# A change to a kernel

A Trainium2 kernel in Tile. Each change is traced through the code before it is run; then its result is given, and at the end why.

## The inputs

From the reference program:

~~~python
D_MODEL = 2048
BATCH = 1
SEQ = 512
DEPTH = 1
CHUNK = 64
D_MIX = D_MODEL
D_CONV = D_MIX // 2
CONV_GROUPS = 8
CONV_WIDTH = 3
D_GLA_V = D_MIX - D_CONV
GLA_HEADS = 4
GLA_DV = D_GLA_V // GLA_HEADS
GLA_DK = GLA_DV // 2
D_GLA_K = GLA_HEADS * GLA_DK
GATE_RANK = 16
GATE_NORMALIZER = 16.0
D_FF = 4 * D_MODEL
EPS = 1e-6
IN_SIZES = (D_CONV, D_CONV, D_CONV, D_GLA_K, D_GLA_K, D_GLA_V, D_GLA_V, GATE_RANK)
D_IN = sum(IN_SIZES)
kernel_name = "hymba_conv_gla_sqrelu_block"
_drawn_inputs = setup_inputs
def setup_inputs(seed: int = 0) -> dict:
    key = jax.random.key(seed)
    ks = jax.random.split(key, 14)
    f32 = jnp.float32
    nrm = lambda k, shape, s: jax.random.normal(k, shape, f32) * s
    gain = lambda k, shape: 1.0 + 0.02 * jax.random.normal(k, shape, f32)
    return {
        "x": jax.random.normal(ks[0], (BATCH, SEQ, D_MODEL), f32),
        "norm1_g": gain(ks[1], (DEPTH, D_MODEL)),
        "w_in": nrm(ks[2], (DEPTH, D_MODEL, D_IN), D_MODEL ** -0.5),
        "w_gate_up": nrm(ks[3], (DEPTH, GATE_RANK, D_GLA_K), GATE_RANK ** -0.5),
        "b_gate": nrm(ks[4], (DEPTH, D_GLA_K), 0.1),
        "conv_w": nrm(ks[5], (DEPTH, D_CONV, CONV_WIDTH), CONV_WIDTH ** -0.5),
        "conv_norm_g": gain(ks[6], (DEPTH, D_CONV)),
        "gla_norm_g": gain(ks[7], (DEPTH, GLA_DV)),
        "w_out": nrm(ks[8], (DEPTH, D_MIX, D_MODEL), D_MIX ** -0.5),
        "norm2_g": gain(ks[9], (DEPTH, D_MODEL)),
        "w_ff1": nrm(ks[10], (DEPTH, D_MODEL, D_FF), D_MODEL ** -0.5),
        "w_ff2": nrm(ks[11], (DEPTH, D_FF, D_MODEL), D_FF ** -0.5),
        "norm_f_g": gain(ks[12], (D_MODEL,)),
    }
def setup_inputs(seed=0):
    import zlib
    import numpy as np
    out = dict(_drawn_inputs(seed))
    spreads = {}
    factors = {'b_gate': 3.608,
     'conv_norm_g': 4.672,
     'gla_norm_g': 7.89,
     'norm2_g': 3.511,
     'norm_f_g': 2.913}
    for name, (base, spread) in spreads.items():
        noise = np.random.default_rng([zlib.crc32(name.encode()), seed]).standard_normal(out[name].shape)
        drawn = base * np.exp(spread * noise) if base else spread * noise
        out[name] = __import__('jax').numpy.asarray(drawn.astype(out[name].dtype))
    for name, factor in factors.items():
        out[name] = (out[name] * factor).astype(out[name].dtype)
    return out
~~~

## The kernel

This version passes the check below. Parts that the changes do not touch are left out, as marked.

~~~python
from contextlib import ExitStack, nullcontext
import concourse.bass as bass
import concourse.tile as tile
from concourse import mybir
from concourse.masks import make_identity
from concourse._compat import with_exitstack
F32 = mybir.dt.float32
F32R = mybir.dt.float32r
AF = mybir.ActivationFunctionType
ALU = mybir.AluOpType
PSUM = bass.MemoryType.PSUM
P = 128
SEQ = 512
D = 2048
NT = SEQ // P
KT = D // P
D_CONV = 1024
NG = 8
HEADS = 4
DK = 128
DV = 256
CHUNK = 64
NCHUNK = SEQ // CHUNK
RANK = 16
D_FF = 4 * D
EPS = 1e-6
UNIT = 1056
HALF = SEQ // 2
NPAIR = D_FF // (2 * P)
FORMS = (1, 5, 7, 3, 6, 2, 4)
RAWS = 4
ORDERS = ((1, 3, 2, 5, 7, 6, 4), (1, 6, 5, 3, 7, 2, 4))
NPRE = 2
# ... lines 34 to 38 left out
):
    nc = tc.nc
    V, S, T, G = nc.vector, nc.scalar, nc.tensor, nc.gpsimd
    const = ctx.enter_context(tc.tile_pool(name="const", bufs=1))
    act = ctx.enter_context(tc.tile_pool(name="act", bufs=1))
    wp = ctx.enter_context(tc.tile_pool(name="wp", bufs=2))
    front = ctx.enter_context(ExitStack())
    ps = front.enter_context(tc.tile_pool(name="ps", bufs=1, space=PSUM))
    def bank(name, tag="mm"):
        return ps.tile([P, 512], F32, name=name, tag=tag, bufs={"mm": 4, "aux": 2, "one": 2}[tag])
    def const_tile(name, shape, dt=F32):
        return const.tile(shape, dt, name=name, tag=name)
    last_cast = [None]
    def unit(src, n, name, pieces=1, before=None):
        raw = wp.tile([P, UNIT], F32, name=f"raw_{name}", tag="raw", bufs=RAWS)
        hi = wp.tile([P, UNIT], F32R, name=f"hi_{name}", tag="hi", bufs=3)
        lo = wp.tile([P, UNIT], F32R, name=f"lo_{name}", tag="lo", bufs=3)
        m = n // pieces
        for p in range(pieces):
            c = slice(p * m, (p + 1) * m)
            if before:
                before(p)
            nc.sync.dma_start(raw[:, c], src[:, c])
            last_cast[0] = S.copy(hi[:, c], raw[:, c])
            V.tensor_tensor(out=lo[:, c], in0=raw[:, c], in1=hi[:, c].bitcast(F32), op=ALU.subtract)
        return hi, lo
    def mm3(dst, l, r, start, stop):
        T.matmul(dst, l[0], r[0], start=start, stop=False)
        T.matmul(dst, l[0], r[1], start=False, stop=False)
        T.matmul(dst, l[1], r[0], start=False, stop=stop)
    def slot(name, i, shape):
        return act.tile(shape, F32R, name=name, tag=f"s{i}")
    pair_tiles = {}
    def parts(name, kt):
        if kt % 2 == 0 or (name, kt // 2) not in pair_tiles:
            pair_tiles[name, kt // 2] = [
                slot(f"{name}{p}_{kt // 2}", kt // 2 + 8 * n, [P, 2, SEQ]) for n, p in enumerate("hl")
            ]
        return [t[:, kt % 2, :] for t in pair_tiles[name, kt // 2]]
    def split_scaled(src, g, name, kt):
        hi, lo = parts(name, kt)
        S.activation(hi, src, AF.Copy, scale=g)
        V.scalar_tensor_tensor(out=lo, in0=src, scalar=g, in1=hi.bitcast(F32), op0=ALU.mult, op1=ALU.subtract)
        return hi, lo
    def split(src, name, kt, into=None):
        hi, lo = into or parts(name, kt)
        S.copy(hi, src)
        V.tensor_tensor(out=lo, in0=src, in1=hi.bitcast(F32), op=ALU.subtract)
        return hi, lo
    def rsqrt_of(dst, a, pool, name):
        t = pool.tile(list(a.shape), F32, name=f"t_{name}", tag=f"rs_t{a.shape[1]}", bufs=1)
# ... lines 90 to 100 left out
    def sum_parts(dst, w, hl):
        T.matmul(dst, w, hl[0], start=True, stop=False)
        T.matmul(dst, w, hl[1], start=False, stop=True)
    def mean_eps(a, ss, n):
        V.tensor_scalar(out=a, in0=ss, scalar1=1.0 / n, scalar2=EPS, op0=ALU.mult, op1=ALU.add)
# ... lines 106 to 139 left out
    def feature_major(wsrc, src, name, hook=None):
        b = bank(f"fm_{name}")
        for kt in range(KT):
            if kt % 8 == 0:
                h, l = unit(wsrc[:, kt * P : (kt + 8) * P], 1024, f"{name}_{kt}")
            c = slice(kt % 8 * P, (kt % 8 + 1) * P)
            mm3(b, (h[:, c], l[:, c]), src[kt], kt == 0, kt == KT - 1)
            if hook:
                hook(kt)
        return b
    def token_major(src, wsrc, w0, nunit, ncol, ktu, name, put, hook=None, before=None, ready=(), ahead=None):
        bs = [bank(f"tm_{name}{i}") for i in range(NT)]
        last = nunit * ktu - 1
        for j in range(nunit):
            if j < len(ready):
                h, l = ready[j]
            else:
                h, l = unit(wsrc[w0 + j], ktu * ncol, f"{name}_{j}", *((2, before) if before and j == 0 else ()))
            for i in range(NT):
                t = slice(i * P, (i + 1) * P)
# ... lines 160 to 170 left out
    def load_quarters(src, i0, n, name, order=(0, 1, 2, 3)):
        raws = [None] * 4
        for q in order:
            raw = wp.tile([P, UNIT], F32, name=f"raw_{name}{q}", tag="raw", bufs=RAWS)
            nc.sync.dma_start(raw[:, :n], src[i0 + q])
            raws[q] = raw[:, :n]
        return raws
    def split_w(src, n, name, own=None):
        if own is None:
            hi = wp.tile([P, UNIT], F32R, name=f"hi_{name}", tag="hi", bufs=3)
            lo = wp.tile([P, UNIT], F32R, name=f"lo_{name}", tag="lo", bufs=3)
        else:
            hi, lo = (own.tile([P, n], F32R, name=f"{e}_{name}", tag=f"own{e}") for e in ("hi", "lo"))
        S.copy(hi[:, :n], src)
        V.tensor_tensor(out=lo[:, :n], in0=src, in1=hi[:, :n].bitcast(F32), op=ALU.subtract)
        return hi, lo
    def plus(in0, in1, n, name, into=None):
        w = into
        if w is None:
            w = sums[-1].tile([P, 1024], F32, name=f"w_{name}", tag="w", bufs=2)[:, :n]
        V.tensor_tensor(out=w, in0=in0, in1=in1, op=ALU.add)
        return w
    def block_forms(src, i0, n, name, order=(0, 1, 2, 3)):
        b12, b11, b21, b22 = load_quarters(src, i0, n, name, order)
        w = {}
        def parts_of(f, own=None):
            if f in (5, 6) and 1 not in w:
                w[1] = plus(b11, b12, n, f"{name}5")
                w["early"] = f == 6
            if f == 6:
                w[3] = plus(w[1], b21, n, f"{name}6", None if w["early"] else w[1])
            if f == 4:
                w[4] = plus(w[3], b22, n, f"{name}4", w[3])
            if f == 7:
                w[7] = plus(b11, b21, n, f"{name}7")
            v = {1: b12, 3: b21, 2: b22, 5: w.get(1), 6: w.get(3), 4: w.get(4), 7: w.get(7)}[f]
            return split_w(v, n, f"{name}{f}", own)
        return parts_of
    keep = front.enter_context(ExitStack())
    kp = keep.enter_context(tc.tile_pool(name="kp", bufs=1))
    kk = kp.tile([P, NT, 512], F32, name="kk", tag="kk")
    alow = kp.tile([P, NT, RANK], F32, name="alow", tag="alow")
    ss1 = kp.tile([P, NT, 2], F32, name="ss1", tag="ss1")
    a1 = kp.tile([P, NT], F32, name="a1", tag="a1")
    r1sq = kp.tile([P, NT], F32, name="r1sq", tag="r1sq")
    def along_free(dst, col, factor, name, pool):
        b = bank(f"{name}_ps", "one")
        d = None
        for i in range(NT + 1):
            if i:
                T.matmul(b[:, (i - 1) * P : i * P], onesg, d, start=True, stop=True)
            if i < NT:
                d = pool.tile([P, P], F32, name=f"{name}_d{i}", tag="diag", bufs=1)
                V.tensor_scalar_mul(d, ident, col[:, i : i + 1])
                yield
        S.activation(dst, b, AF.Copy, scale=factor)
    v_keep = [tc.dram_tile([P, NT, DV], F32, name=f"v_keep{h}") for h in range(HEADS)]
# ... lines 228 to 235 left out
    def next_bank(name):
        tag = ("mm", "mm", "mm", "mm", "aux", "aux", "one", "one")[banks_taken[0] % 8]
        banks_taken[0] += 1
        return bank(name, tag)
    with tc.tile_pool(name="mb", bufs=1) as mb:
        sums.append(mb)
        uforms = [{} for _ in range(KT // 2)]
        xp = [None] * (KT // 2)
        def x_pair(p):
            tag = ("b4", "b4", "w")[p % 3]
            xp[p] = mb.tile([P, 2, SEQ], F32, name=f"xt_{p}", tag=tag, bufs={"b4": 4, "w": 2}[tag])
            return xp[p]
        def load_u(p):
            part = x_pair(p)
            nc.sync.dma_start(part, x_t[:, 2 * p : 2 * p + 2, :])
            for m in range(2):
                S.activation(part[:, m, :], part[:, m, :], AF.Copy, scale=g1t[:, 2 * p + m : 2 * p + m + 1])
                u.append(parts("u", 2 * p + m))
            hi, lo = pair_tiles["u", p]
            S.copy(hi, part)
            V.tensor_tensor(out=lo, in0=part, in1=hi.bitcast(F32), op=ALU.subtract)
        def load_first(kt):
            part = (xp[kt // 2] if kt % 2 else x_pair(kt // 2))[:, kt % 2, :]
            nc.sync.dma_start(part, x_t[:, kt, :])
            S.activation(part, part, AF.Copy, scale=g1t[:, kt : kt + 1])
            u.append(split(part, "u", kt))
        def u_forms(p):
            b = xp[p].rearrange("p a (b c) -> p (a b) c", b=2)
            t75, t63 = (
                mb.tile([P, 2, HALF], F32, name=f"uf{n}_{p}", tag=("q", "t", "x", "v")[p % 2 * 2 + n]) for n in range(2)
# ... lines 266 to 271 left out
            hi, lo = (mb.tile([P, 4, HALF], F32R, name=f"U{q}{p}", tag=f"U{q}{p}") for q in "hl")
# ... lines 273 to 308 left out
        def norm1():
            for i in range(NT):
                for c in range(2):
                    xi = mb.tile([P, D // 2], F32, name=f"x_{i}{c}", tag="b4", bufs=4)
                    nc.gpsimd.dma_start(xi, x[i * P : (i + 1) * P, c * (D // 2) : (c + 1) * (D // 2)])
                    S.activation(xi, xi, AF.Square, accum_out=ss1[:, i, c : c + 1])
                    yield
            V.tensor_reduce(out=a1, in_=ss1, op=ALU.add, axis=mybir.AxisListType.X)
            mean_eps(a1, a1, D)
            rsqrt_of(r1, a1, mb, "r1")
            V.tensor_tensor(out=r1sq, in0=r1, in1=r1, op=ALU.mult)
            yield from along_free(r1b, r1, float(P), "r1b", mb)
        steps1 = norm1()
        def project_v(n):
            dst = {}
            had = {}
            def value(f, name, in1, kind):
                t = mb.tile([P, 2, HALF], F32, name=f"{name}_{n}", tag=name)
                V.tensor_tensor(out=t, in0=dst[f].rearrange("p (a b) -> p a b", a=2), in1=in1, op=kind)
                had[name] = t
            def block(f, q, in1, kind):
                t = mb.tile([P, 2, HALF], F32, name=f"c{q}_{n}", tag="b4", bufs=4)
                V.tensor_tensor(out=t, in0=dst[f].rearrange("p (a b) -> p a b", a=2), in1=in1, op=kind)
                nc.gpsimd.dma_start(v_keep[2 * n + q % 2][:, q // 2 * 2 : q // 2 * 2 + 2, :], t)
            for grp in range(2):
                forms = block_forms(w_v, 4 * (2 * n + grp), 1024, f"v{n}{grp}", (0, 2, 3, 1) if grp == 0 else (0, 1, 2, 3))
                for f in ORDERS[grp]:
                    hi, lo = forms(f)
                    if f not in dst:
                        while len(dst) > 1 and later_copies:
                            later_copies.pop(0)()
                        dst[f] = next_bank(f"v_{n}{f}")
                    for k in range(4):
                        c = slice(k * HALF, (k + 1) * HALF)
                        ah, al = uforms[4 * grp + k][f]
                        for i in range(2):
                            t = slice(i * P, (i + 1) * P)
                            for e, (l, r) in enumerate(((ah, hi), (ah, lo), (al, hi))):
                                T.matmul(
                                    dst[f][:, i * HALF : (i + 1) * HALF], l[:, t], r[:, c],
                                    start=grp == k == i == e == 0, stop=grp == 1 and k == 3 and e == 2,
                                    skip_group_check=True,
                                )
# ... lines 352 to 354 left out
                    if f == 1:
                        had["q"] = mb.tile([P, 2, HALF], F32, name=f"q_{n}", tag="q")
                        S.copy(had["q"], dst[f].rearrange("p (a b) -> p a b", a=2))
                    if f == 6:
                        value(f, "t", had["q"], ALU.subtract)
                    if f == 5:
                        value(f, "x", had["t"], ALU.add)
                    if f == 3:
                        block(f, 0, had["x"], ALU.add)
                    if f == 7:
                        value(f, "v", had["t"], ALU.add)
                        block(f, 2, had["x"], ALU.add)
                    if f == 2:
                        block(f, 1, had["q"], ALU.add)
                    if f == 4:
                        block(f, 3, had["v"], ALU.subtract)
        for n in range(2):
            project_v(n)
        for _ in steps1:
            pass
        def feature_pair(g, name):
            forms = block_forms(w_pairs, 4 * g, 1024, name)
            def product(f, dst, start):
                hi, lo = forms(f)
                for p in range(KT // 2):
                    c = slice(p * P, (p + 1) * P)
                    sh, sl = uforms[p][f]
                    for m, (l, r) in enumerate(((hi, sh), (hi, sl), (lo, sh))):
                        T.matmul(
                            dst[:, :HALF], l[:, c], r, start=start and p == m == 0,
                            stop=p == KT // 2 - 1 and m == 2, skip_group_check=True,
                        )
            def half(tag):
                return mb.tile([P, HALF], F32, name=f"{tag}_{name}", tag=tag)
            ba, bc, bd, bb, be = (next_bank(f"{k}_{name}") for k in "acdbe")
            y = mb.tile([P, 2, SEQ], F32, name=f"y_{name}", tag="b4", bufs=4)
# ... lines 391 to 410 left out
        def times_r1(y):
            V.tensor_tensor(
                out=y, in0=y, in1=r1b.rearrange("p (a b) -> p a b", a=1).to_broadcast([P, 2, SEQ]), op=ALU.mult
            )
# ... lines 415 to 429 left out
    with tc.tile_pool(name="mix", bufs=1, reuse_waits="tile") as mix:
        def wide(name, tag, bufs=1):
            return mix.tile([P, NT, 512], F32, name=name, tag=tag, bufs=bufs)
        r1sb = mix.tile([P, SEQ], F32, name="r1sb", tag="r1sb")
        eab = mix.tile([P, SEQ], F32, name="eab", tag="eab")
        temps = mix.tile([P, NT, 512], F32R, name="temps", tag="yr", bufs=2)
        graw = mix.tile([96, 512], F32, name="graw", tag="ha")
        g3 = temps[:96, 1, :]
        kd = [kk, wide("kk_odd", "kk2")]
        al3 = mix.tile([P, NT, 96], F32R, name="al3", tag="al3")
        alt = temps[:96, 2, :]
        dec_ps = bank("dec", "one")
        dec = mix.tile([P, HEADS * NCHUNK], F32, name="dec_s", tag="dec_s")
        def gate_alt():
            b = bank("altr", "aux")
            for i in range(NT):
                T.transpose(b[:96, i * P : (i + 1) * P], al3[:, i, :].bitcast(F32), ident)
            S.copy(alt, b[:96, :])
        mag = wide("mag", "og0")
        ls = wide("ls", "og1")
        def gate_in(i):
            b = bank(f"lg_{i}", "aux")
            T.matmul(b, alt[:, i * P : (i + 1) * P], g3, start=True, stop=True)
            S.activation(mag[:, i, :], b, AF.Abs)
            V.tensor_scalar_min(ls[:, i, :], b, 0.0)
        def gate_log():
            S.activation(mag, mag, AF.Exp, scale=-1.0)
            S.activation(mag, mag, AF.Ln, bias=1.0)
            V.tensor_tensor(out=ls, in0=ls, in1=mag, op=ALU.subtract)
        def gate_decay(i):
            hl = [mix.tile([P, 512], F32R, name=f"ls{p}_{i}", tag=f"{'hc'[i % 2]}{p}") for p in "hl"]
# ... lines 461 to 463 left out
            t = mix.tile([P, 512], F32, name=f"ge_{i}", tag="ha")
# ... lines 465 to 480 left out
        def load_head(h):
            vv = mix.tile([P, NT, DV], F32, name=f"vv_{h}", tag="vv", bufs=3)
            nc.gpsimd.dma_start(vv, v_keep[h])
            qt = mix.tile([P, SEQ], F32, name=f"q_{h}", tag="q", bufs=3)
            nc.gpsimd.dma_start(qt, q_keep[h // 2][:, h % 2, :])
            vq[h] = vv, qt
# ... lines 487 to 505 left out
        def gates():
            yield from (None,) * 10
            gate_setup()
            yield from (None,) * 6
            gate_alt()
            yield from along_free(eab, a1, float(P) * EPS, "eab", mix)
            V.tensor_copy(g3, graw)
            V.tensor_tensor(out=g3[32:64], in0=graw[32:64], in1=g3[32:64].bitcast(F32), op=ALU.subtract)
            yield from (None,) * 3
            for i in range(NT):
                gate_in(i)
                yield
            gate_log()
            yield from (None,) * 20
            for i in range(NT):
                gate_decay(i)
                yield from (None,) * 4
            og.extend(wide(f"og_{n}", f"og{n}") for n in range(2))
            for h in range(HEADS):
                nc.gpsimd.dma_start(og[h // 2][:, h % 2 * 2 : h % 2 * 2 + 2, :], og_keep[h])
        def gla(h):
            states = []
            o = [bank(f"o_{h}{d}", "aux") for d in range(2)]
            if h + 2 < HEADS:
                load_head(h + 2)
            vv, qt = vq[h]
            def outputs(c):
                t = slice(c * CHUNK, (c + 1) * CHUNK)
                for d in range(2):
                    T.matmul(
                        o[d][:, t], states[c][:, d * P : (d + 1) * P], qt[:, t], start=True, stop=True,
                        skip_group_check=True,
                    )
            for c in range(NCHUNK):
                i = c // 2
                kv = bank(f"kv_{c}{h}", "one")
                T.matmul(
                    kv[:, :DV], kd[c % 2][:, i, h * DK : (h + 1) * DK], vv[:, i, :],
                    start=True, stop=True,
                )
                st = mix.tile([P, DV], F32, name=f"st_{c}{h}", tag="st", bufs=4)
                if c == 0:
                    V.tensor_copy(st, kv[:, :DV])
                else:
                    V.scalar_tensor_tensor(
                        out=st, in0=states[-1], scalar=dec[:, h * NCHUNK + c : h * NCHUNK + c + 1],
                        in1=kv[:, :DV], op0=ALU.mult, op1=ALU.add,
                    )
                states.append(st)
                if c:
                    outputs(c - 1)
                yield from (None,) * 4
            outputs(NCHUNK - 1)
            sq = [mix.tile([P, SEQ], F32, name=f"osq_{h}{d}", tag=f"hs{d}") for d in range(2)]
            for d in range(2):
                S.activation(sq[d], o[d], AF.Square)
            V.tensor_tensor(out=sq[0], in0=sq[0], in1=sq[1], op=ALU.add)
            hl = [mix.tile([P, SEQ], F32R, name=f"os{p}_{h}", tag=f"h{p}") for p in "hl"]
            split(sq[0], None, None, hl)
            yield from (None,) * 8
            m = bank(f"om_{h}", "one")
            sum_parts(m, onesr, hl)
            a = mix.tile([P, SEQ], F32, name=f"oa_{h}", tag="ha")
            V.scalar_tensor_tensor(out=a, in0=m, scalar=0.5 / DK, in1=eab, op0=ALU.mult, op1=ALU.add)
            rs = mix.tile([P, SEQ], F32, name=f"ors_{h}", tag="hs1")
            rsqrt_of(rs, a, mix, f"o{h}")
            for d in range(2):
                k = 2 * h + d
                g = og[k // 4][:, k % 4, :]
                t = mix.tile([P, SEQ], F32, name=f"oy_{k}", tag="hs0")
                V.scalar_tensor_tensor(
                    out=t, in0=o[d], scalar=glag[:, d : d + 1], in1=rs, op0=ALU.mult, op1=ALU.mult
                )
                V.tensor_tensor(out=g, in0=t, in1=g, op=ALU.mult)
            yield
        yraw = []
        def conv(j, hook, hook_last, before_last):
            if j % 4 == 0:
                yraw.append(wide(f"y_{j}", "yr", bufs=2))
            def tiles():
                cb = mix.tile([P, SEQ], F32, name=f"cb_{j}", tag="cb", bufs=2)
                nc.gpsimd.dma_start(cb, cb_keep[j // 2][:, j % 2, :])
                return cb, mix.tile([P, SEQ], F32, name=f"cc_{j}", tag=f"hs{j}" if j < NPRE else "cc")
            def up_tile():
                up = mix.tile([P, SEQ + 2], F32, name=f"up_{j}", tag="up")
                V.memset(up[:, 0:2], 0.0)
                return up
            if j < NPRE:
                (cb, cc), up = tiles(), up_tile()
                nc.gpsimd.dma_start(cc, ch_keep[0][j // 2][:, j % 2, :])
                nc.gpsimd.dma_start(up[:, 2:], ch_keep[1][j // 2][:, j % 2, :])
                yield from (None,) * (20 if j else 36)
                b = up[:, 2:]
            else:
                n = 2 * (j - NPRE)
                b = feature_major(w_feat[n], u, f"cc{j}", hook)
                cb, cc = tiles()
                V.tensor_tensor(out=cc, in0=b, in1=r1sb, op=ALU.mult)
                before_last()
                b = feature_major(w_feat[n + 1], u, f"ch{j}", hook_last)
                up = up_tile()
            V.tensor_tensor(out=up[:, 2:], in0=b, in1=cc, op=ALU.mult)
            yield
            cv = mix.tile([P, SEQ], F32, name=f"cv_{j}", tag="cv")
            w = lambda k: cwt[:, 3 * j + k : 3 * j + k + 1]
            S.activation(cv, up[:, 0:SEQ], AF.Copy, scale=w(0))
            for k in (1, 2):
                V.scalar_tensor_tensor(
                    out=cv, in0=up[:, k : k + SEQ], scalar=w(k), in1=cv, op0=ALU.mult, op1=ALU.add
                )
                yield
            V.tensor_tensor(out=cv, in0=cb, in1=cv, op=ALU.mult)
            sq = mix.tile([P, SEQ], F32, name=f"csq_{j}", tag=f"hs{j}" if j < NPRE else "cc")
            S.activation(sq, cv, AF.Square)
            hl = [mix.tile([P, SEQ], F32R, name=f"cs{p}_{j}", tag=f"c{p}") for p in "hl"]
            yield
            split(sq, None, None, hl)
            yield from (None,) * 8
            m = bank(f"cm_{j}", "one")
            sum_parts(m, onesr, hl)
            a = mix.tile([P, SEQ], F32, name=f"ca_{j}", tag="ca")
            V.tensor_tensor(out=a, in0=m, in1=eab, op=ALU.add)
            rs = mix.tile([P, SEQ], F32, name=f"crs_{j}", tag="ha" if j < NPRE else "up")
            rsqrt_of(rs, a, mix, f"c{j}")
            V.scalar_tensor_tensor(
                out=yraw[j // 4][:, j % 4, :], in0=cv, scalar=cgt[:, j : j + 1], in1=rs,
                op0=ALU.mult, op1=ALU.mult,
            )
            yield
        def y_conv(j):
            yt[8 + j] = split(yraw[j // 4][:, j % 4, :], "y", 8 + j)
        def y_last(kt):
            if kt < 8:
                yt[kt] = split(og[kt // 4][:, kt % 4, :], "y", kt)
            elif kt < 15:
                y_conv(kt - 8)
            if kt in (5, 9):
                w_ready.append(unit(w_out[len(w_ready)], 1024, f"ready{kt}"))
        def first_convs():
            gens = [conv(j, None, None, None) for j in range(NPRE)]
            for n in range(80):
                next(gens[0], None)
                if n >= 40:
                    next(gens[1], None)
                yield
        ahead = first_convs()
        def all_steps():
            for _ in gates():
                next(ahead, None)
                yield
            yield from ahead
            for h in range(HEADS):
                yield from gla(h)
                yield from (None,) * 6
        steps = all_steps()
        rest = [iter(())]
        calls = [0]
        def hook(kt):
            calls[0] += 1
            next(steps, None)
            if calls[0] % 2:
                next(steps, None)
            next(ahead, None)
            next(rest[0], None)
        def flush():
            for g in (steps, rest[0]):
                for _ in g:
                    pass
        for j in range(NPRE, NG):
            last = j == NG - 1
            g = conv(j, hook, y_last if last else hook, flush if last else lambda: None)
            next(g)
            rest[0] = g
        for _ in rest[0]:
            pass
        y_conv(NG - 1)
    keep.close()
    a_keep = [tc.dram_tile([7, P, 4, HALF], F32, name=f"a_keep{q}") for q in range(8)]
    a_parts = {q: [tc.dram_tile([4, P, 4, HALF], F32R, name=f"a_{e}{q}") for e in "hl"] for q in range(0, 8, 2)}
    a_last = tc.dram_tile([2, P, 4, HALF], F32, name="a_last")
    c_keep = [[tc.dram_tile([P, 2, HALF], F32, name=f"c_keep{n}{q}") for q in range(4)] for n in range(4)]
    sums.append(ctx.enter_context(tc.tile_pool(name="wt", bufs=1, reuse_waits="tile")))
    hf = ctx.enter_context(tc.tile_pool(name="hf", bufs=1))
    late = ExitStack()
    res = late.enter_context(tc.tile_pool(name="res", bufs=1))
    chunks = [slice(0, 512), slice(512, 1024), slice(1024, 1536), slice(1536, 1792), slice(1792, 2048)]
    xs = [
        [None] * NT for _ in chunks
    ]
    def load_xs(n):
        for i in range(NT):
            if n < 4:
                xs[n][i] = res.tile([P, 512], F32, name=f"xr_{n}{i}", tag=f"x{n % 2}{i}")
            else:
                xs[n][i] = xs[3][i][:, HALF:]
            if n < 3:
                nc.gpsimd.dma_start(xs[n][i], x[i * P : (i + 1) * P, chunks[n]])
            elif n == 3:
                nc.gpsimd.dma_start(xs[n][i], x[i * P : (i + 1) * P, 1536:2048])
    for n in range(2):
        load_xs(n)
    ss2 = const_tile("ss2", [P, NT, 5])
    r2 = const_tile("r2", [P, NT])
    wide_forms = {}
    hforms = [{} for _ in range(KT // 2)]
    PLACES = {7: 0, 5: 1, 3: 2, 1: 3, 6: 5, 2: 6, 4: 7}
    h_tiles, summed = {}, set()
    def h_load(p, pool):
        h = h_tiles[p] = pool.tile([P, 8, HALF], F32, name=f"h_{p}", tag="h", bufs=2)
        for e, k0 in ((0, 3), (1, 6)):
            kt = 2 * p + e
            n, k = divmod(kt, 4) if kt < 12 else divmod(kt - 6, 2)
            b = bank(f"htr_{kt}", "aux")
            for i in range(NT):
                T.transpose(b[:, i * P : (i + 1) * P], xs[n][i][:, k * P : (k + 1) * P], ident)
            to = h[:, k0 : k0 + 2, :].rearrange("p a b -> p (a b)")
            if p < 7:
                S.activation(to, b, AF.Copy, scale=g2t[:, kt : kt + 1])
            else:
                V.scalar_tensor_tensor(
                    out=to, in0=b, scalar=g2t[:, kt : kt + 1], in1=r1b, op0=ALU.mult, op1=ALU.mult
                )
    def h_sums(p, pool):
        if p not in h_tiles:
            h_load(p, pool)
        h = h_tiles[p]
        summed.add(p)
        V.tensor_tensor(
            out=h[:, 0:2, :], in0=h[:, 4:5, :].to_broadcast([P, 2, HALF]), in1=h[:, 3:8:4, :], op=ALU.subtract
        )
        V.tensor_tensor(out=h[:, 5, :], in0=h[:, 3, :], in1=h[:, 1, :], op=ALU.subtract)
        V.tensor_tensor(out=h[:, 2, :], in0=h[:, 6, :], in1=h[:, 5, :], op=ALU.subtract)
    def h_pair(p, pool):
        if p not in summed:
            h_sums(p, pool)
        h = h_tiles[p]
        if p < 4:
            if p == 0:
                for n, f in enumerate(FORMS):
                    wide_forms[f] = [
                        hf.tile([P, 4, HALF], F32R, name=f"S{q}{f}", tag=f"h{2 * n + m}") for m, q in enumerate("hl")
# ... lines 747 to 752 left out
        for e, (a, b) in enumerate(((0, 4), (5, 8))):
            hi, lo = (
                act.tile([P, 4, HALF], F32R, name=f"S{q}{p}{e}", tag=f"s{2 * (p - 4) + e + 8 * m}")
# ... lines 756 to 765 left out
    with tc.tile_pool(name="n2", bufs=1) as n2:
        ready = {}
        def first_weights():
            forms = block_forms(w_ff1, 0, 1024, "f1_0")
            for f in (1, 5, 7):
                ready[f] = forms(f, res if f == 7 else None)
            ready["forms"] = forms
        def out_chunk(n, wsrc, w0, nunit, ncol, ktu, hook, ready=(), ahead=None):
            def put(i, b):
                xc = xs[n][i][:, :ncol]
                last_added[0] = V.tensor_tensor(out=xc, in0=b[:, :ncol], in1=xc, op=ALU.add)
                sq = bank(f"sq2_{n}{i}", "one")
                S.activation(sq[:, :ncol], xc, AF.Square, accum_out=ss2[:, i, n : n + 1])
                for c in range(chunks[n].start, chunks[n].stop, HALF):
                    keep_x = c_keep[c % 1024 // HALF][i // 2 * 2 + c // 1024]
                    nc.gpsimd.dma_start(keep_x[:, i % 2, :], xc[:, c - chunks[n].start :][:, :HALF])
            token_major(yt, wsrc, w0, nunit, ncol, ktu, f"op{n}", put, hook, None, ready, ahead)
        def steps_of(n, at):
            def hook(j):
                if j == 1 and n:
                    with tc.issue_after(last_cast[0].ins):
                        for i in range(NT):
                            xc = xs[n - 1][i][:, : chunks[n - 1].stop - chunks[n - 1].start]
                            S.activation(xc, xc, AF.Copy, scale=r1[:, i : i + 1])
                for what, p in at.get(j, ()):
                    what(p, n2)
            return hook
# ... lines 793 to 804 left out
        def multiply(f, dst, start, pairs=range(8)):
            hi, lo = ready[f]
            if 7 in pairs:
                del ready[f]
            for p in pairs:
                c = slice(p * P, (p + 1) * P)
                sh, sl = hforms[p][f]
                for m, (l, r) in enumerate(((hi, sh), (hi, sl), (lo, sh))):
                    T.matmul(
                        dst[:, :HALF], l[:, c], r, start=start and p == m == 0,
                        stop=p == 7 and m == 2, skip_group_check=True,
                    )
        first_banks = {f: bank(f"f1{k}_0") for f, k in ((1, "a"), (5, "c"), (7, "d"))}
# ... lines 818 to 822 left out
        def behind_splits():
            both = ExitStack()
            for ins in last_split:
                both.enter_context(tc.issue_after(ins.ins))
            return both
        a2 = n2.tile([P, NT], F32, name="a2", tag="a2")
# ... lines 829 to 836 left out
    def fbank(name):
        return fb.tile([P, 512], F32, name=name, tag="fb", bufs=8)
    stage = ctx.enter_context(tc.tile_pool(name="stage", bufs=1, reuse_waits="tile"))
    PLACE = {1: 0, 2: 1, 4: 2, 7: 3, 5: 4, 6: 5, 3: 6}
    first = [(hf, f"h{n}") for n in range(14)]
    second = [(act, f"s{k + 8 * m}") for e in range(2) for k in range(e, 8, 2) for m in range(2)]
    def in_slot(slot, name, dt=F32R):
        return slot[0].tile([P, 4, HALF], dt, name=name, tag=slot[1])
    aforms = {}
    raw_forms = {}
    def form_load(blk, grp, k):
        f = ORDERS[grp][k]
        if grp == 0 and PLACE[f] > 2:
            aforms[blk, 0, f] = [in_slot(first[2 * k + e], f"a{'hl'[e]}{blk}0{f}") for e in range(2)]
            for dst, src in zip(aforms[blk, 0, f], a_parts[2 * blk]):
                nc.gpsimd.dma_start(dst, src[PLACE[f] - 3])
            return
        m = 2 if (blk, grp) == (3, 1) else 4
        name = f"st_{blk}{grp}{f}"
        raw = stage.tile([P, 4, HALF], F32, name=name, tag="st", bufs=4)
        nc.gpsimd.dma_start(raw[:, :m, :], a_keep[2 * blk + grp][PLACE[f]][:, :m, :])
        raw_forms[blk, grp, k] = raw
    def form_split(blk, grp, k):
        f = ORDERS[grp][k]
        raw = raw_forms[blk, grp, k]
        if (blk, grp) == (3, 1):
# ... lines 863 to 871 left out
    AGENDA_FIRST = (
# ... lines 873 to 875 left out
    AGENDA = (
# ... lines 877 to 880 left out
    for blk in range(4):
# ... lines 882 to 885 left out
        for p, _, what, g, k in sorted(todo, key=lambda t: t[:2]):
            agenda.setdefault((8 * blk - 2 + p // 7, p % 7), []).append((what, blk, g, k))
    def on_agenda(*key):
        for what, *args in agenda.get(key, ()):
            what(*args)
    with tc.tile_pool(name="f1", bufs=1, reuse_waits="tile") as f1:
        for g in range(NPAIR):
            if g == 1:
                front.close()
                fb = ctx.enter_context(tc.tile_pool(name="fb", bufs=1, space=PSUM, reuse_waits="tile"))
            forms = block_forms(w_ff1, 4 * g, 1024, f"f1_{g}") if g else ready["forms"]
            def product(f, dst, start, pairs=range(8)):
                if f not in ready:
                    with behind_splits() if g == 1 else nullcontext():
                        ready[f] = forms(f)
                multiply(f, dst, start, pairs)
                if 7 in pairs:
                    on_agenda(g - NPAIR, FORMS.index(f))
            def half(name, bufs=2):
                return f1.tile([P, HALF], F32, name=f"{name}_{g}", tag=name, bufs=bufs)
# ... lines 906 to 908 left out
            else:
                ba, bc, bd, bb, be = (fbank(f"f1{k}_{g}") for k in "acdbe")
            y = f1.tile([P, 8, HALF], F32, name=f"y_{g}", tag="y", bufs=2)
            product(1, ba, g > 0, range(8) if g else (7,))
# ... lines 913 to 928 left out
            S.activation(y[:, 2, :], ba[:, :HALF], AF.Relu)
            V.tensor_tensor(out=y[:, 3, :], in0=be[:, :HALF], in1=v_, op=ALU.subtract)
            S.activation(y[:, 0:2, :], y[:, 0:2, :], AF.Relu)
            S.activation(y[:, 3, :], y[:, 3, :], AF.Relu)
            S.activation(y[:, 0:4, :], y[:, 0:4, :], AF.Square)
            if g >= NPAIR - 2:
                nc.gpsimd.dma_start(a_last[g - NPAIR + 2], y[:, 0:4, :])
                continue
            V.tensor_tensor(
                out=y[:, 4:6, :], in0=y[:, 0:1, :].to_broadcast([P, 2, HALF]), in1=y[:, 1:4:2, :], op=ALU.subtract
            )
            V.tensor_tensor(out=y[:, 6, :], in0=y[:, 1, :], in1=y[:, 5, :], op=ALU.subtract)
            V.tensor_tensor(out=y[:, 7, :], in0=y[:, 2, :], in1=y[:, 6, :], op=ALU.subtract)
            if g // 4 not in a_parts:
                nc.gpsimd.dma_start(
                    a_keep[g // 4][:, :, g % 4, :].rearrange("f p c -> p f c"), y[:, 1:8, :]
                )
                continue
            hi = stage.tile([P, 4, HALF], F32R, name=f"yh_{g}", tag="st", bufs=4)
            S.copy(hi, y[:, 4:8, :])
            lo = y[:, 4:8, :].bitcast(F32R)
            V.tensor_tensor(out=lo, in0=y[:, 4:8, :], in1=hi.bitcast(F32), op=ALU.subtract)
            nc.gpsimd.dma_start(a_keep[g // 4][:3, :, g % 4, :].rearrange("f p c -> p f c"), y[:, 1:4, :])
            for dst, src in zip(a_parts[g // 4], (hi, lo)):
                nc.gpsimd.dma_start(dst[:, :, g % 4, :].rearrange("f p c -> p f c"), src)
    with tc.tile_pool(name="ff", bufs=1, reuse_waits="tile") as ff:
        def product2(blk, grp, f, m, dst, hi, lo):
            ah, al = aforms[blk, grp, f]
            for k in range(m):
                c = slice(k * HALF, (k + 1) * HALF)
                for i in range(2):
                    t = slice(i * P, (i + 1) * P)
                    d = dst[:, i * HALF : (i + 1) * HALF]
                    for e, (l, r) in enumerate(((ah, hi), (ah, lo), (al, hi))):
                        T.matmul(
                            d, l[:, k, t], r[:, c], start=grp == k == i == e == 0,
                            stop=grp == 1 and k == m - 1 and e == 2, skip_group_check=True,
                        )
        def evict(blk, n, f, dst, had):
            p = dst[f].rearrange("p (a b) -> p a b", a=2)
            def value(name, in0, in1, kind, bufs):
                t = ff.tile([P, 2, HALF], F32, name=f"{name}_{blk}{n}", tag=name[0], bufs=bufs)
                V.tensor_tensor(out=t, in0=in0, in1=in1, op=kind)
                return t
            def block(q, in0, in1, kind):
                t = value(f"c{q}", in0, in1, kind, 4)
                for i in range(2):
                    k = q // 2 * 2 + i
                    S.activation(t[:, i, :], t[:, i, :], AF.Copy, scale=r2[:, k : k + 1])
                nc.gpsimd.dma_start(c_keep[n][q], t, accum_op=ALU.add)
            if f == 1:
                had["q"] = ff.tile([P, 2, HALF], F32, name=f"q_{blk}{n}", tag="q", bufs=1)
                S.copy(had["q"], p)
            if f == 6:
                had["t"] = value("t", p, had["q"], ALU.subtract, 1)
            if f == 5:
                had["x"] = value("x", p, had["t"], ALU.add, 1)
            if f == 3:
                block(0, p, had["x"], ALU.add)
            if f == 7:
                had["v"] = value("v", p, had["t"], ALU.add, 1)
                block(2, p, had["x"], ALU.add)
            if f == 2:
                block(1, p, had["q"], ALU.add)
            if f == 4:
                block(3, p, had["v"], ALU.subtract)
        x3t = None
        def load_x(n):
            for i in range(NT):
                for c in range(2):
                    nc.gpsimd.dma_start(x3t[i][c][:, n, :], c_keep[n][i // 2 * 2 + c][:, i % 2, :])
        order = (0, 2, 1, 3)
        units_of = [(n, j) for n in order for j in range(2)]
        early = {}
        def ask_early():
            for g in range(2):
                early["a", g] = ff.tile([P, 4, HALF], F32, name=f"raw_a{g}", tag=f"early{g}")
                nc.sync.dma_start(early["a", g], a_last[g])
            for n, j in units_of[:4]:
                early[n, j] = stage.tile([P, 4, HALF], F32, name=f"raw_e{n}{j}", tag="st", bufs=4)
                nc.sync.dma_start(early[n, j].rearrange("p a b -> p (a b)"), w_ff2_last[2 * n + j])
        for blk in range(4):
            for n in range(4):
                dst = {f: fbank(f"f2_{blk}{n}{f}") for f in ORDERS[1]}
                had = {}
                for grp in range(2):
                    m = 2 if (blk, grp) == (3, 1) else 4
                    src, i0 = (
                        (w_ff2, 4 * (8 * blk + 2 * n + grp)) if blk < 3
                        else ((w_ff2, 4 * (24 + n)), (w_ff2_short, 4 * n))[grp]
                    )
                    forms = block_forms(src, i0, m * HALF, f"f2_{blk}{n}{grp}")
                    due = []
                    for f in ORDERS[grp]:
                        product2(blk, grp, f, m, dst[f], *forms(f))
                        due.append(f)
                        if grp == 1 and len(due) > (3 if m == 2 else 1):
                            evict(blk, n, due.pop(0), dst, had)
                        on_agenda(8 * blk + 2 * n + grp, ORDERS[grp].index(f))
                    for f in due if grp else ():
                        evict(blk, n, f, dst, had)
                    if (blk, n, grp) == (3, 1, 0):
                        ask_early()
                    if (blk, grp) == (3, 0):
                        if n == 0:
                            x3t = [
                                [in_slot(second[7 + 2 * i + c], f"x3_{i}{c}", F32) for c in range(2)] for i in range(NT)
                            ]
                        else:
                            load_x(n - 1)
        slots = first + second[:7]
        taken = [0]
        def next_slot(name):
            taken[0] += 1
            return in_slot(slots[taken[0] - 1], name)
        def pair_split(src, name):
            hi, lo = next_slot(f"{name}h"), next_slot(f"{name}l")
            last_cast[0] = S.copy(hi, src)
            V.tensor_tensor(out=lo, in0=src, in1=hi.bitcast(F32), op=ALU.subtract)
            return hi, lo
        w2 = {}
        def last_weights(n, j):
            if (n, j) in early:
                raw = early[n, j]
            else:
                raw = wp.tile([P, UNIT], F32, name=f"raw_e{n}{j}", tag="raw", bufs=RAWS)[:, :1024]
                nc.sync.dma_start(raw, w_ff2_last[2 * n + j])
                raw = raw.rearrange("p (a b) -> p a b", a=4)
            hi, lo = pair_split(raw, f"w{n}{j}")
            for e in range(2):
                w2[n, 2 * j + e] = [t[:, 2 * e : 2 * e + 2, :].rearrange("p a b -> p (a b)") for t in (hi, lo)]
        load_x(3)
        a = []
        for g in range(2):
            hl = pair_split(early["a", g], f"e{g}")
            for e in range(2):
                a.append([[t[:, (1, 0, 2, 3)[2 * e + row], :] for t in hl] for row in range(2)])
        for n, j in units_of:
            last_weights(n, j)
        gft = [stage.tile([P, 4, HALF], F32, name=f"gft{c}", tag="st", bufs=4) for c in range(2)]
        for c in range(2):
            nc.gpsimd.dma_start(
                gft[c], gf[:, c * 1024 : (c + 1) * 1024].to_broadcast([P, 1024]).rearrange("p (a b) -> p a b", a=4)
            )
        ss3 = ff.tile([P, NT, 5], F32, name="ss3", tag="ss3")
        V.memset(ss3, 0.0)
        def flat(t, n):
            return t[n // 2][:, 2 * (n % 2) : 2 * (n % 2) + 2, :].rearrange("p a b -> p (a b)")
        for i in range(NT):
            t = slice(i * P, (i + 1) * P)
            ti = slice(i % 2 * P, (i % 2 + 1) * P)
            x3 = [flat(x3t[i], n) for n in range(4)]
            for n in order:
                b = fbank(f"e_{i}{n}")
                halves = [slice(0, HALF), slice(HALF, 512)] if (i, n) == (NT - 1, 3) else [slice(0, 512)]
                for h, c in enumerate(halves):
                    for k in range(4):
                        ah, al = a[k][i // 2]
                        mm3(b[:, c], (ah[:, ti], al[:, ti]), [w[:, c] for w in w2[n, k]], k == 0, k == 3)
                    V.scalar_tensor_tensor(
                        out=x3[n][:, c], in0=b[:, c], scalar=r2[:, i : i + 1], in1=x3[n][:, c], op0=ALU.mult, op1=ALU.add
                    )
                    sq = ff.tile([P, 2, HALF], F32, name=f"sq3_{n}{i}{h}", tag="c", bufs=4)
                    with tc.issue_after(last_cast[0].ins) if i == 0 else nullcontext():
                        S.activation(
                            sq.rearrange("p a b -> p (a b)")[:, c], x3[n][:, c], AF.Square,
                            accum_out=ss3[:, i, n + h : n + h + 1],
                        )
                    if n < 3:
                        V.tensor_tensor(out=x3[n], in0=x3[n], in1=flat(gft, n), op=ALU.mult)
                    else:
                        if h == 0:
                            x3g = ff.tile([P, 2, HALF], F32, name=f"x3g_{i}", tag="x", bufs=1)
                            x3g = x3g.rearrange("p a b -> p (a b)")
                        V.tensor_tensor(out=x3g[:, c], in0=x3[n][:, c], in1=flat(gft, n)[:, c], op=ALU.mult)
            a3 = ff.tile([P, 1], F32, name=f"a3_{i}", tag="a3", bufs=2)
            r3 = ff.tile([P, 1], F32, name=f"r3_{i}", tag="r3", bufs=2)
            V.tensor_reduce(out=a3, in_=ss3[:, i, :], op=ALU.add, axis=mybir.AxisListType.X)
            mean_eps(a3, a3, D)
            rsqrt_of(r3, a3, ff, f"f{i}")
            cs = [slice(n * 512, (n + 1) * 512) for n in range(4)]
            for n in range(2):
# ... lines 1111 to 1115 left out
def laid_out(inputs):
    import numpy as np
    get = lambda n: np.ascontiguousarray(inputs[n])
    def units(w, ktu, ncol):
        k, n = w.shape
        w = w.reshape(k // (P * ktu), ktu, P, n // ncol, ncol).transpose(3, 0, 2, 1, 4)
        return np.ascontiguousarray(w).reshape(-1, P, ktu * ncol)
# ... lines 1123 to 1125 left out
    for j in range(NPRE, NG):
        for base in (D_CONV, 2 * D_CONV):
            feat.append(w[:, base + j * P : base + (j + 1) * P])
    pairs = [w[:, O0:A0], *(w[:, c : c + NPRE * P] for c in (D_CONV, 2 * D_CONV)), w[:, Q0:K0], w[:, : NG * P]]
    wo = np.concatenate([get("w_out")[0][1024:], get("w_out")[0][:1024]])
    ff2 = get("w_ff2")[0]
    def quarters(w, m):
        w = w.reshape(m, 2, P, 2, 4, HALF).transpose(4, 1, 3, 2, 0, 5).reshape(4, 4, P, m * HALF)
        return w[:, [1, 0, 2, 3]]
# ... lines 1135 to 1137 left out
    def feature_pairs(w):
        n = w.shape[1] // (2 * P)
        w = w.reshape(8, 2, P, n, 2, P).transpose(3, 1, 4, 2, 0, 5).reshape(n, 4, P, 8 * P)
        return np.ascontiguousarray(w[:, [1, 0, 2, 3]]).reshape(4 * n, P, 8 * P)
# ... lines 1142 to 1163 left out
def build(nc, shapes):
    args = [nc.dram_tensor(f"in_{n}", s, F32, kind="ExternalInput").ap() for n, s in shapes.items()]
    args.append(nc.dram_tensor("out_0", (SEQ, D), F32, kind="ExternalOutput").ap())
    with tile.TileContext(nc) as tc:
        hymba_kernel(tc, *args)
def kernel(**inputs):
    import numpy as np
    import concourse.bacc as bacc
    from concourse.bass_utils import run_bass_kernel_spmd
    arrays = {n: np.ascontiguousarray(a) for n, a in laid_out(inputs).items()}
    nc = bacc.Bacc("TRN2", target_bir_lowering=False, num_devices=1, dynamic_dma_scratch_size=8192)
    build(nc, {n: a.shape for n, a in arrays.items()})
    r = run_bass_kernel_spmd(nc, [{f"in_{n}": a for n, a in arrays.items()}], core_ids=[0])
    return r.results[0]["out_0"][None]
~~~

## The check

Each version is built for the chip and then run in the instruction-level simulator with its race detector on. The run must end, and the outputs must be finite and agree with the reference within bounds. A version can fail by a data race, a semaphore race, a deadlock, NaN or inf, wrong values, a read of memory that it has not written, or a refusal by the build. The simulator fills memory that was never written with NaN and refuses most reads of bytes that still belong to an earlier tile. Tile gives a tile its slot at its first write; tiles of one tag take their slots in the order in which the code first writes them, while other ready work may be reordered; a deadlock over slots is found when the kernel is built. The race detector takes semaphore waits and drains, with what follows from them, as order. Queue order serves between TensorE's matmuls and transposes, except in the row-tile case below; on another engine it does not order a compute instruction's write after an earlier compute instruction's read, whatever the distance. It also counts as data races, when nothing orders them, two engines on one PSUM bank and 32-partition quadrant, reads included; two matmuls from different row tiles of one tiling mode into one bank and quadrant; and two Pool instructions in which different Q7 cores both read or both write the same 16 partitions, the cores being counted from each operand's start partition. A wait on an engine's compute instruction covers its earlier compute instructions. Most reads of SBUF or PSUM bytes last written under another tensor's name are refused, padding included.

## Change 1, to the kernel above

~~~diff
--- before.py
+++ after.py
@@ -594,7 +594,7 @@
                 (cb, cc), up = tiles(), up_tile()
                 nc.gpsimd.dma_start(cc, ch_keep[0][j // 2][:, j % 2, :])
                 nc.gpsimd.dma_start(up[:, 2:], ch_keep[1][j // 2][:, j % 2, :])
-                yield from (None,) * (20 if j else 36)
+                yield from (None,) * (20 if j else 60)
                 b = up[:, 2:]
             else:
                 n = 2 * (j - NPRE)
@@ -643,9 +643,9 @@
                 w_ready.append(unit(w_out[len(w_ready)], 1024, f"ready{kt}"))
         def first_convs():
             gens = [conv(j, None, None, None) for j in range(NPRE)]
-            for n in range(80):
+            for n in range(104):
                 next(gens[0], None)
-                if n >= 40:
+                if n >= 64:
                     next(gens[1], None)
                 yield
         ahead = first_convs()
@@ -1007,10 +1007,12 @@
             for n, j in units_of[:4]:
                 early[n, j] = stage.tile([P, 4, HALF], F32, name=f"raw_e{n}{j}", tag="st", bufs=4)
                 nc.sync.dma_start(early[n, j].rearrange("p a b -> p (a b)"), w_ff2_last[2 * n + j])
+        due = []
+        def evict_one():
+            evict(*due.pop(0))
         for blk in range(4):
             for n in range(4):
-                dst = {f: fbank(f"f2_{blk}{n}{f}") for f in ORDERS[1]}
-                had = {}
+                dst, had = {}, {}
                 for grp in range(2):
                     m = 2 if (blk, grp) == (3, 1) else 4
                     src, i0 = (
@@ -1018,15 +1020,19 @@
                         else ((w_ff2, 4 * (24 + n)), (w_ff2_short, 4 * n))[grp]
                     )
                     forms = block_forms(src, i0, m * HALF, f"f2_{blk}{n}{grp}")
-                    due = []
+                    waiting = 1 if m == 4 else 3 if n == 3 else 5
                     for f in ORDERS[grp]:
-                        product2(blk, grp, f, m, dst[f], *forms(f))
-                        due.append(f)
-                        if grp == 1 and len(due) > (3 if m == 2 else 1):
-                            evict(blk, n, due.pop(0), dst, had)
+                        hi, lo = forms(f)
+                        if grp == 0:
+                            dst[f] = fbank(f"f2_{blk}{n}{f}")
+                        product2(blk, grp, f, m, dst[f], hi, lo)
+                        if grp == 1:
+                            due.append((blk, n, f, dst, had))
+                        if due and (grp == 0 or len(due) > waiting):
+                            evict_one()
                         on_agenda(8 * blk + 2 * n + grp, ORDERS[grp].index(f))
-                    for f in due if grp else ():
-                        evict(blk, n, f, dst, had)
+                    while due and grp == 1 and (blk < 3 or n == 3):
+                        evict_one()
                     if (blk, n, grp) == (3, 1, 0):
                         ask_early()
                     if (blk, grp) == (3, 0):
~~~

### Trace

**Step 1. Hunks in order.**
- Hunk 1: conv 0's idle steps go from 36 to 60. It moves the uses of `up_0`, `cv_0`, `cs*_0` and bank `cm_0`.
- Hunk 2: `first_convs` runs 104 steps instead of 80, and conv 1 starts at step 64 instead of 40. It moves tags `cb`, `up`, `cv`, `ch`/`cl`, `ca`, `ha`, `hs1` and a bank of tag `one`.
- Hunk 3: `due` becomes one list for the whole second product, popped by `evict_one`.
- Hunk 4: `dst` starts empty for each `n`.
- Hunk 5: banks of tag `fb` are asked for inside grp 0, the threshold becomes `waiting`, evictions run in the next grp 0, and the flush is conditional.

**Step 2. Do the new step counts finish both generators?** Conv 0 has 60 yields, then 1 after the `up` product, 2 in the `k` loop, 1 after `csq`, 8, and 1 at the end: 73 yields. It ends on its 74th `next`, at step n=73, below 104. Conv 1 has 20+13=33 yields and gets steps 64 to 103, which is 40 calls. Both finish inside `first_convs`.

**Step 3. Do conv 0 and conv 1 collide with each other?** Conv 0 multiplies at n=60, writes `cv_0` at 61, reads `up_0` last at 62 and `cb_0` last at 63. At n=64 it splits, and then conv 1 begins: `cb_1`, `cc_1`, `up_1`. `up` has one buffer, and `up_0` was last read at 62, so `up_1` has its slot. The spacing between the two is consistent.

**Step 4. Where do these steps fall among the hook calls?** `hook` does `next(steps, None)`, again when `calls[0] % 2`, then `next(ahead, None)`, then `next(rest[0], None)`. While gates run, each step of `steps` also does `next(ahead, None)`. A pair of calls therefore gives 3 gate steps and 5 steps of `ahead`. For pair k (calls 2k+1 and 2k+2), n runs from 5k to 5k+4: three in the odd call, two in the even one.

Gates: 10 idle, `gate_setup` at g=11, `gate_alt` at 17, `eab` written at 21, `gate_in` at 24 to 27, `gate_log` at 28, `gate_decay` at 48, 52, 56 and 60. Gates end at g=64, so the rate holds through call 42.

**Step 5. Is `eab` written before the moved reads?** Conv 0's `in1=eab` is at n=72, which is after g=44. Conv 1's is at n=96, after g=59. `eab` comes at g=21, so both reads follow the write.

**Step 6. Do `ch`/`cl` clash with `gate_decay`?** Its tiles take `ch`/`cl` when i is odd: g=52 and g=60. Conv 1 splits at n=88 (g=54) and `sum_parts` reads at n=96 (g=59). The window lies between the two odd calls. The body of `gate_decay` is partly left out, but it is called as a plain function without yields. Conv 2 also uses these tags, and its place must be found too.

**Step 7. Where does conv 2 fall?** The loop `for j in range(NPRE, NG)` runs `next(g)` for j=2: two `feature_major` calls of 16 hooks each, so 32 calls. Thirty-two calls are pairs k=0 to 15, covering n=0 to 79. With 80 steps `first_convs` was exhausted exactly there; with 104, n=80 to 103 fall after it.

After call 32, conv 2 does `up = up_tile()`, whose first write is `V.memset(up[:, 0:2], 0.0)`, and the product into `up[:, 2:]`. It then yields and becomes `rest[0]`.

**Step 8. Can `up_2` get its slot?** `up` has `bufs=1`. `up_1` was first written at n=64 (k=12, call 26), before `up_2` in the code. Its readers in conv 1: 20 idle steps occupy n=64 to 83, the product is at n=84, `S.activation(cv, up[:, 0:SEQ]...)` at n=85, and the last tap at n=86. All come after n=79. So the memset of `up_2` waits until `up_1`'s taps at n=85 and 86 have run. This alone is only a delay, since other ready work may pass it.

**Step 9. Can those taps run?** They write `cv_1`, and tag `cv` also has one buffer. Conv 2 writes `cv_2` at its first `rest` step. Call 33 (k=16) does n=80, 81, 82, then `next(rest[0])`, which emits `cv_2`. Call 34 does n=83 and 84, then the last tap of conv 2. Call 35 does n=85, which emits `cv_1`. In code order the first writes of `cv` are `cv_0`, `cv_2`, `cv_1`. Tiles of one tag are first written in that order, so `cv_1` must wait for `cv_2` to be written, read and released.

**Step 10. Following the chain.** `cv_2` is written by `S.activation(cv, up[:, 0:SEQ], AF.Copy, scale=w(0))` from `up_2`. `up_2` waits for the slot of `up_1`. `up_1` is released after the taps that write `cv_1`. `cv_1` waits for the slot of `cv_2`. The cycle is closed: `cv_2` → `up_2` → `up_1`'s release → `cv_1` → `cv_2`. Reordering other work does not open it, because each edge is a data dependence or a slot order. Before the change `cv_1` was emitted at n=61 and `up_1` last read at n=62, both before call 32, so the cycle did not exist.

**Step 11. `cb` for comparison.** With two buffers the order is `cb_0` (n=0), `cb_2` (after call 16), `cb_1` (n=64, call 26). `cb_0` is last read at n=63, so `cb_1` has a slot.

**Step 12. Does the eviction change add a fault?** In blk 3 with n=0, `waiting` is 5: forms 1 and 6 are evicted in grp 1, leaving 5, 3, 7, 2, 4. In n=1's grp 0, form 1 takes the eighth bank, forms 3 and 2 take the banks of the old 1 and 6, and each product evicts one more. Banks come free ahead of need. The tuples hold their own `dst` and `had`, so rebinding does not lose them. The five leftovers are gone before `load_x(n - 1)`, and n=3 is flushed before `load_x(3)`. `q`, `t`, `x`, `v` are used up before the next `n` writes them. This hunk closes clean.

**Step 13. Weighing.** The only fault found is the slot cycle between tags `up` and `cv`. It follows from printed counts, holds on every schedule, and is met while slots are allotted, before any value is computed. The forecast is a deadlock reported when the kernel is built.

Verdict before the run: it deadlocks (chance of passing: 4 in 100).

### Result

The version deadlocked.

~~~text
DeadlockException: Deadlock detected!
Tile up_2_4711 (needed by I-4712, InstMemset from kernel.py::591) is waiting for a slot of tag 'up' of pool 'mix' (bufs=1); all of that tag's slots are held by up_1_4661.
Tile og_1_4845 (needed by I-4848, InstDMACopy from kernel.py::525) is waiting for a slot of tag 'og1' of pool 'mix' (bufs=1); all of that tag's slots are held by ls_4464.
Tile cb_3_4899 (needed by I-4900, InstDMACopy from kernel.py::587) is waiting for a slot of tag 'cb' of pool 'mix' (bufs=2); all of that tag's slots are held by cb_1_4658, cb_2_4584.
Tile vv_3_5082 (needed by I-5083, InstDMACopy from kernel.py::483) is waiting for a slot of tag 'vv' of pool 'mix' (bufs=3); all of that tag's slots are held by vv_0_4506, vv_1_4510, vv_2_4852.
Tile q_3_5084 (needed by I-5085, InstDMACopy from kernel.py::485) is waiting for a slot of tag 'q' of pool 'mix' (bufs=3); all of that tag's slots are held by q_0_4508, q_1_4512, q_2_4854.
Tile yh_4_5872 (needed by I-5874, InstTensorCopy from kernel.py::85) is waiting for a slot of tag 's4' of pool 'act' (bufs=1); all of that tag's slots are held by uh_4_427.
Tile fm_ch4_5136 (needed by I-5143, InstMatmult from kernel.py::66) is waiting for a slot of tag 'mm' of pool 'ps' (bufs=4); all of that tag's slots are held by fm_cc3_4714, fm_cc4_5009, fm_ch2_4588, fm_ch3_4903.
Tile hi_cc5_8_5301 (needed by I-5304, InstTensorCopy from kernel.py::62) is waiting for a slot of tag 'hi' of pool 'wp' (bufs=3); all of that tag's slots are held by hi_cc5_0_5243, hi_ch4_0_5138, hi_ch4_8_5186.
Tile raw_cc6_8_5528 (needed by I-5531, InstDMACopy from kernel.py::61) is waiting for a slot of tag 'raw' of pool 'wp' (bufs=4); all of that tag's slots are held by raw_cc5_8_5300, raw_cc6_0_5470, raw_ch5_0_5365, raw_ch5_8_5413.
If the tiles on a line above must be live at the same time, raise bufs= for their tag or give some of them another tag.
  line 1181, in kernel: build(nc, {n: a.shape for n, a in arrays.items()})
[cut]
~~~

## Trying a fix

Steps 7 to 10 found this fault: `up_2_4711`, needed by the memset `I-4712`, waits for `up_1_4661` in the one `up` slot of `mix`. Conv 1's 20 idle steps cause it; with 8, `cv_1` comes at n=73, after `cv_0`'s last use and before `cv_2`.

~~~diff
--- before.py
+++ after.py
@@ -595,5 +595,5 @@
                 nc.gpsimd.dma_start(cc, ch_keep[0][j // 2][:, j % 2, :])
                 nc.gpsimd.dma_start(up[:, 2:], ch_keep[1][j // 2][:, j % 2, :])
-                yield from (None,) * (20 if j else 60)
+                yield from (None,) * (8 if j else 60)
                 b = up[:, 2:]
             else:
~~~

Conv 1 reads `up_1` last at n=74, before call 32 ends at n=79, so `up_2` gets its slot. It splits at n=76 and sums at n=84, one step before `gate_decay(1)` takes `ch` and `cl`. `cv_2` waits for `cv_1`'s last read at n=84, which needs nothing from conv 2. The new risk is `cm_1` and `crs_1` falling after `gate_decay(0)`, whose body is partly left out. Later evictions remain untested; a pass is likely. Chance of passing: 85 in 100.

The patched version passed the check.

The run confirms the forecast: the patched version builds and passes, though it was not run on a chip. The patch cures the fault by putting `cv_1` ahead of `cv_2` again, as it was before the change. It gives up part of conv 1's delay: its product comes at n=72, not n=84, against n=60 before the change. The risk around `gate_decay`, partly left out, did not show. The 20 idle steps stood in the code before the change too; only with the start moved from step 40 to step 64 do they put conv 1's taps after call 32.

## Why change 1 failed

The deciding rule is the check's: tiles of one tag are first written in code order. Two one-buffer tags whose slots go to two generators in opposite orders can then wait on each other: here `up` goes to conv 1 first and `cv` to conv 2 first. Before the change, conv 1's taps were emitted at n=61 and 62, ahead of conv 2's `up_tile()`, so both tags went to conv 1 first. The build's message shows the `up` leg; the `cv` leg is read from the code.

On a chip. The build stops while the instructions are being ordered, so no program exists and nothing reaches a chip.

The trace in hindsight. The forecast was right, and steps 7 to 10 decided it by count. Step 1 counts five hunks, but the diff has four: the `dst, had` line belongs to the third, and the step's hunk 5 is the fourth. Step 6 left conv 2's `ch`/`cl` place open: its split falls in call 36, which in the failing version comes just after conv 1's at n=88. Step 12's eviction reasoning could not be tested by the first run, since the build stopped. The patched version keeps those hunks and passes, which agrees with step 12.

To carry over. When a generator's start or idle steps are moved, recount where each first write of a tag falls against those of the other generators that share it: two tags whose slots go to two generators in opposite orders can close a slot cycle, most easily where each has one buffer.
